# A change to a kernel

A Trainium2 kernel in raw Bass. Each change is traced through the code before it is run; then its result is given, and at the end why.

## The inputs

From the reference program:

~~~python
D_MODEL = 1024
BATCH = 1
SEQ = 2048
DEPTH = 1
DEC_BATCH = 1
DEC_SEQ = 64
PAST_LEN = 512
CHUNK = 64
EPS = 1e-6
NEG_INF = -1e30
A_HEADS = 8
A_KV_HEADS = 2
A_HEAD_DIM = 64
A_GROUP = A_HEADS // A_KV_HEADS
A_WIDTH = A_HEADS * A_HEAD_DIM
A_KV_WIDTH = A_KV_HEADS * A_HEAD_DIM
WINDOW = 128
WIN_CHUNKS = WINDOW // CHUNK
ROPE_DIM = A_HEAD_DIM // 4
ROPE_THETA = 500000.0
ATTN_SCALE = A_HEAD_DIM ** -0.5
B_HEADS = 4
B_KEY_DIM = 128
B_VAL_DIM = 128
B_KEY_WIDTH = B_HEADS * B_KEY_DIM
B_WIDTH = B_HEADS * B_VAL_DIM
COL_SIZES = (A_WIDTH, A_KV_WIDTH, A_KV_WIDTH, A_WIDTH,
             B_KEY_WIDTH, B_KEY_WIDTH, B_WIDTH, B_WIDTH,
             D_MODEL, D_MODEL)
W_IN_COLS = (A_WIDTH + 2 * A_KV_WIDTH + A_WIDTH + 2 * B_KEY_WIDTH
             + 2 * B_WIDTH + 2 * D_MODEL)
kernel_name = 'hybrid_swa_sink_hgrn2_gated_merge_stream_step'
_drawn_inputs = setup_inputs
def setup_inputs(seed: int = 0) -> dict:
    key = jax.random.key(seed)
    ks = jax.random.split(key, 16)
    f32 = jnp.float32
    nrm = jax.random.normal
    return {
        'x_prompt': nrm(ks[0], (BATCH, SEQ, D_MODEL), f32),
        'x_sample': nrm(ks[1], (DEC_BATCH, DEC_SEQ, D_MODEL), f32),
        'cache_attn_k': nrm(ks[2], (DEPTH, DEC_BATCH, WINDOW, A_KV_HEADS, A_HEAD_DIM), f32),
        'cache_attn_v': nrm(ks[3], (DEPTH, DEC_BATCH, WINDOW, A_KV_HEADS, A_HEAD_DIM), f32),
        'state_hgrn': 0.5 * nrm(ks[4], (DEPTH, DEC_BATCH, B_HEADS, B_KEY_DIM, B_VAL_DIM), f32),
        'norm_gain': 1.0 + 0.01 * nrm(ks[5], (DEPTH, D_MODEL), f32),
        'w_in': nrm(ks[6], (DEPTH, D_MODEL, W_IN_COLS), f32) * D_MODEL ** -0.5,
        'attn_sinks': 0.5 * nrm(ks[7], (DEPTH, A_HEADS), f32),
        'hgrn_lb_logits': 0.1 * nrm(ks[8], (DEPTH + 1, B_KEY_WIDTH), f32),
        'hgrn_norm_gain': 1.0 + 0.01 * nrm(ks[9], (DEPTH, B_WIDTH), f32),
        'w_branch_a': nrm(ks[10], (DEPTH, A_WIDTH, D_MODEL), f32) * A_WIDTH ** -0.5,
        'w_branch_b': nrm(ks[11], (DEPTH, B_WIDTH, D_MODEL), f32) * B_WIDTH ** -0.5,
        'w_out': nrm(ks[12], (DEPTH, D_MODEL, D_MODEL), f32) * D_MODEL ** -0.5,
        'final_norm_gain': 1.0 + 0.01 * nrm(ks[13], (D_MODEL,), f32),
    }
def setup_inputs(seed=0):
    import zlib
    import numpy as np
    out = dict(_drawn_inputs(seed))
    spreads = {}
    factors = {'norm_gain': 5.022, 'attn_sinks': 8.0, 'hgrn_norm_gain': 8.0, 'final_norm_gain': 5.483}
    for name, (base, spread) in spreads.items():
        noise = np.random.default_rng([zlib.crc32(name.encode()), seed]).standard_normal(out[name].shape)
        drawn = base * np.exp(spread * noise) if base else spread * noise
        out[name] = __import__('jax').numpy.asarray(drawn.astype(out[name].dtype))
    for name, factor in factors.items():
        out[name] = (out[name] * factor).astype(out[name].dtype)
    return out
~~~

## The kernel

This version passes the check below. Parts that the changes do not touch are left out, as marked.

~~~python
from contextlib import ExitStack
import concourse.mybir as mybir
F32 = mybir.dt.float32
F32R = mybir.dt.float32r
BF16 = mybir.dt.bfloat16
I32 = mybir.dt.int32
ACT = mybir.ActivationFunctionType
ALU = mybir.AluOpType
AX = mybir.AxisListType
P = 128
D_MODEL = 1024
SEQ, DEC_SEQ = 2048, 64
CHUNK = 64
EPS = 1e-6
NEG_INF = -1e30
WINDOW = 128
HEAD_DIM = 64
A_KV = 2
A_GROUP = 4
ATTN_SCALE = HEAD_DIM ** -0.5
ROPE_DIM = HEAD_DIM // 4
ROPE_THETA = 500000.0
PAST_LEN = 512
B_HEADS = 4
CHUNKS = (SEQ + DEC_SEQ) // CHUNK
GROUPS = 3
NCH = CHUNKS // GROUPS
T = NCH * CHUNK
SUBS = [(0, 5), (5, NCH)]
HALF = max(b - a for a, b in SUBS) * CHUNK
KT = D_MODEL // P
TILES = [(i * P, min(P, T - i * P)) for i in range((T + P - 1) // P)]
# ... lines 33 to 55 stand in the diff
def steps(last):
    out = []
# ... lines 58 to 61 left out
    def recurrence(n, h):
        return [(k[:-1], h, int(k[-1])) for k in hgrn[n]] if h >= 0 else []
# ... lines 64 to 70 left out
    for n, half in list(enumerate(heads))[2:]:
# ... lines 72 to 74 left out
        parts = [[t for t in chunk if 0 <= t[1] < NCH], [("evac", *half)], recurrence(i, h - 1)]
# ... lines 76 to 79 left out
        if i == 4:
            out.append(("keys", h, 0))
        if i == 0 and h >= 2:
# ... lines 83 to 95 stand in the diff
        out.append(("out", p // 4, p % 4))
    return out
def banks(step):
    kind, a, b = step
    return {"v_win": [7 - a], "k_win": [4], "scores": [3, 4], "probs_t": [5], "attend": [6],
            "kend_t": [7 - b], "v_t": [7 - b], "scores_b": [7 - 2 * b], "update": [3, 4, 5, 6, 7],
            "read_out": [7 - b], "sum_sq": [7 - 2 * b], "x_sum": [6 + a]}.get(kind, [])
def plan(last):
# ... lines 104 to 111 stand in the diff
            bs = banks(s) if s[0] != "evac" else []
        place[s] = bs
        for b in bs:
# ... lines 115 to 122 left out
def program(nc, x, x_t, w, cache_k, cache_v, state, norm_gain, sinks, lb_logits, hgrn_gain, final_gain,
# ... lines 124 to 127 left out
    top = [base]
    def sb(name, shape, dt=F32, at=None):
        size = 2 if dt == BF16 else 4
        for n in shape[1:]:
            size *= n
        size = (size + 31) // 32 * 32
        if at is None:
            at = top[0]
            top[0] += size
        return nc.alloc_sbuf_tensor_at(name, shape, dt, offset=at), at, at + size
    def own(name, shape, dt=F32, at=None):
        return sb(name, shape, dt, at)[0]
    x_hi = own("x_hi", [P, KT, T], F32R)
    x_lo, at_x_lo, _ = sb("x_lo", [P, KT, T], F32R)
    x_raw = own("x_raw", [P, KT, T], F32, at_x_lo)
    ga_hi, at_ga_hi, _ = sb("ga_hi", [P, NCH, A_GROUP, CHUNK], F32R)
    gb_hi, at_gb_hi, _ = sb("gb_hi", [P, B_HEADS, T], F32R)
    ga_lo, at_ga_lo, _ = sb("ga_lo", [P, NCH, A_GROUP, CHUNK], F32R)
    gb_lo, at_gb_lo, _ = sb("gb_lo", [P, B_HEADS, T], F32R)
    q_rot = own("q_rot", [P, NCH, A_GROUP, CHUNK], F32, at_ga_hi)
    attn_o = own("attn_o", [P, NCH, A_GROUP, CHUNK], F32, at_ga_lo)
# ... lines 149 to 166 stand in the diff
    decay = own("decay", [P, B_HEADS, NCH])
    gain, gain_b = own("gain", [P, KT]), own("gain_b", [P, B_HEADS])
    sink, neg_sink = own("sink", [P, 4]), own("neg_sink", [P, 4])
    lb, one_lb, logit = own("lb", [P, 4]), own("one_lb", [P, 4]), own("logit", [P, 2, 4])
    eps, pad, root = own("eps", [P, 1]), own("pad", [P, 1]), own("root", [P, 1])
    amask, keep = own("amask", [P, 1]), own("keep", [P, 1], I32)
    rmax, nmax, sarg = own("rmax", [P, 2, 4]), own("nmax", [P, 2, 4]), own("sarg", [P, 2, 4])
# ... lines 174 to 209 stand in the diff
    read = [nc.alloc_semaphore(f"bank{b}_read") for b in range(8)]
    sem = nc.alloc_semaphore
    w_landed = [sem(f"w_landed{s}") for s in range(SLOTS)]
    w_high, w_split = sem("w_high"), sem("w_split")
    piece_used = sem("piece_used")
    consts_in, consts_made = sem("consts_in"), sem("consts_made")
    lb_max, lb_exp, lb_made = sem("lb_max"), sem("lb_exp"), sem("lb_made")
    rope_in, flags_in = sem("rope_in"), sem("flags_in")
    k_roped, q_roped, raw_free = sem("k_roped"), sem("q_roped"), sem("raw_free")
    windows_out = sem("windows_out")
# ... lines 220 to 226 stand in the diff
    ob_copied, finished, gated_a = sem("ob_copied"), sem("finished"), sem("gated_a")
    merged = sem("merged")
    x_landed = [[sem(f"x_landed{s}{q}") for q in range(4)] for s in range(2)]
    x_squared, x_added, x_summed = [[sem(f"{n}{s}") for s in range(2)]
                                    for n in ("x_squared", "x_added", "x_summed")]
    x_scaled, x_high, x_split = sem("x_scaled"), sem("x_high"), sem("x_split")
    gain_in, logit_in = sem("gain_in"), sem("logit_in")
    res_in = [sem(f"res_in{i}") for i in range(NT)]
    summed, y_root, y_made, y_out = sem("summed"), sem("y_root"), sem("y_made"), sem("y_out")
    act_step, dve_step = sem("act_step"), sem("dve_step")
# ... lines 237 to 240 left out
    def wait_full(eng, g, last, step, b):
        eng.wait_ge(full[b], use(g, last, step, b) + 1)
    def wait_read(eng, g, last, step, b):
        eng.wait_ge(read[b], START + use(g, last, step, b) + 1)
    def wait_block_read(eng, g, last, name):
# ... lines 246 to 248 left out
        wait_read(eng, g, last, halves[1], bank_of(last, halves[1]))
    def wait_bank_free(eng, g, last, step, b):
        eng.wait_ge(read[b], START + use(g, last, step, b))
    def bank_of(last, step):
        return PLAN[last][1][step][0]
    def sub(s):
# ... lines 255 to 265 stand in the diff
        body(GROUPS - 1, True)
    def add_squares(eng, s, gn):
        n = sub(s)[1] - sub(s)[0]
        v = x_acc[:, s, :, 0:n]
        for q in range(1, 4):
            eng.wait_ge(x_squared[s], 4 * gn + q + 1)
            eng.tensor_tensor(v, v, x_sq[:, (3 * s + q - 1) % 2, :, 0:n], ALU.add).then_inc(x_added[s], 1)
            eng.wait_ge(x_added[s], 3 * gn + q)
        eng.tensor_tensor(v[:, 0], v[:, 0], v[:, 1], ALU.add).then_inc(x_summed[s], 1)
    block = ctx.enter_context(nc.Block())
    @block.sync
# ... lines 277 to 291 stand in the diff
                k = slice(2 * q, 2 * q + 2)
                sp.dma_start(x_raw[:, k, lo:hi], x_t[g, :, k, lo:hi]).then_inc(x_landed[s][q], 16)
        fetch_x(0, 0)
        sp.dma_start(gain[:], norm_gain).then_inc(gain_in, 16)
        load_block(0, 0, False)
        fetch_x(0, 1)
# ... lines 298 to 323 stand in the diff
                        sp.dma_start(res[0:n, i, :], x[g, t0:t0 + n, :]).then_inc(res_in[i], 16)
            if not last:
                for b in range(SLOTS):
                    load_block(g + 1, b, True)
            for i, (t0, n) in enumerate(TILES):
                sp.wait_ge(y_made, NT * g + i + 1)
                sp.dma_start(y[g, t0:t0 + n, :], res[0:n, i, :]).then_inc(y_out, 16)
        groups(sp, body)
        sp.wait_ge(y_out, START + 16 * NT * GROUPS)
        sp.wait_ge(windows_out, 16 * 4 * GROUPS)
        sp.wait_ge(first_out, START + 16 * B_HEADS * GROUPS)
        sp.wait_ge(last_out, START + 16 * B_HEADS * GROUPS)
# ... lines 336 to 351 stand in the diff
                    low(g + 1, b)
        low(0, 0)
# ... lines 354 to 358 left out
    def _(act):
        links = [0]
        def link(ins):
            links[0] += 1
            ins.then_inc(act_step, 1)
            act.wait_ge(act_step, links[0])
# ... lines 365 to 371 stand in the diff
            n = hi - lo
            if kind == "x_square":
                for q in range(4):
                    act.wait_ge(x_landed[s][q], 16 * (gn + 1))
                    dst = x_acc[:, s, :, 0:n]
                    if q:
                        k = 3 * s + q - 1
                        dst = x_sq[:, k % 2, :, 0:n]
# ... lines 380 to 397 left out
        for step in X_STEPS:
# ... lines 399 to 404 left out
        def body(g, last):
            act.sem_clear(act_step)
# ... lines 407 to 416 stand in the diff
                if kind == "evac":
                    step = ("proj", a, s)
# ... lines 419 to 504 left out
                elif kind == "read_out":
# ... lines 506 to 516 left out
                    if s == 1:
                        for r in range(2):
                            wait_read(act, g, last, ("read_out", a, r), 7 - r)
                        act.activation(sq_hi[:], sq[:], ACT.Copy).then_inc(sq_high, 1)
                elif kind == "sum_sq":
                    b = banks(step)[0]
                    lo, hi = (0, 512) if s == 0 else (512, T)
# ... lines 524 to 541 stand in the diff
                    ahead(f"wo{a}{s}")
                    if (a, s) == (1, 3) and not last:
# ... lines 544 to 556 left out
    def _(dve):
        links = [0]
        def link(ins):
            links[0] += 1
            ins.then_inc(dve_step, 1)
            dve.wait_ge(dve_step, links[0])
# ... lines 563 to 596 left out
        dve.tensor_tensor(logit[:], logit[:], lb[:, None, :].broadcast_to([P, 2, 4]),
                          ALU.subtract).then_inc(lb_max, 1)
# ... lines 599 to 601 left out
        link(dve.tensor_tensor(lb[:], lb[:], logit[:, 0, :], ALU.mult))
        link(dve.tensor_scalar(one_lb[:], lb[:], -1.0, 1.0, ALU.mult, ALU.add))
# ... lines 604 to 616 stand in the diff
                                     in1=fgain[0:n, :], op0=ALU.mult, op1=ALU.mult).then_inc(y_made, 1)
        def rotate(dst, first):
# ... lines 619 to 624 left out
        def body(g, last):
            dve.sem_clear(dve_step)
            links[0] = 0
            for step in steps(last):
# ... lines 629 to 773 left out
                elif kind == "finish":
# ... lines 775 to 777 left out
                    dve.wait_ge(ob_copied, 2 * (B_HEADS * g + h + 1))
                    wait_block_read(dve, g, last, f"bg{h}")
                    link(dve.reciprocal(rs[:], rs[:]))
                    link(dve.scalar_tensor_tensor(out=ob[:], in0=ob[:], scalar=gain_b[:, h:h + 1], in1=rs[:],
# ... lines 782 to 807 stand in the diff
                        r = res[0:n, i, 512 * a:512 * a + 512]
                        wait_full(dve, g, last, ("out", a, 0), b)
                        dve.wait_ge(res_in[i], 16 * (g + 1))
                        dve.tensor_tensor(r, r, pb[b][0:n, :], ALU.add).then_inc(read[b], 1)
# ... lines 812 to 815 left out
                                final_norm(g, i - 2)
                elif kind.startswith("x_"):
                    prepare_x(step, g, g + 1, last)
            for i in range(NT - 2 if last else 0, NT):
                final_norm(g, i)
# ... lines 821 to 830 stand in the diff
                lo, hi = sub(s)
# ... lines 832 to 834 left out
                pe.matmul(pb[b][:, 0:hi - lo], ones[:], x_acc[:, s, 0, 0:hi - lo],
                          start=True, stop=True).then_inc(full[b], 1)
        pe.wait_ge(consts_made, 1)
        for step in X_STEPS:
            prepare_x(step, None, 0, False)
# ... lines 840 to 851 stand in the diff
                            pe.wait_ge(x_split, 8 * g + 4 * s + k // 2 + 1)
# ... lines 853 to 865 stand in the diff
                            pe.wait_ge(finished, START + B_HEADS * (g + 1))
                    wait_bank_free(pe, g, last, step, bank)
                    for k in range(4):
                        if kind == "ya":
                            out = pb[bank][:, 0:hi - lo].rearrange("p (c t) -> p c t", t=CHUNK)
                            m_h, m_l = ga_hi[:, c0:c1, k, :], ga_lo[:, c0:c1, k, :]
                        else:
                            out = pb[bank][:, 0:hi - lo]
                            m_h, m_l = gb_hi[:, k, lo:hi], gb_lo[:, k, lo:hi]
                        kk = k + 4 * (kind == "yb")
                        ins = three_pass(out, w_hi[SLOT[b]][:, kk, :], w_lo[SLOT[b]][:, kk, :],
                                         m_h, m_l, k == 0, k == 3)
                    ins.then_inc(full[bank], 1)
# ... lines 879 to 885 stand in the diff
                    wait_bank_free(pe, g, last, step, bank)
                    for i, c in enumerate(cs):
                        ins = pe.transpose(pb[bank][:, i * P:(i + 1) * P], v_t[:, c * CHUNK:c * CHUNK + P], ident[:])
                    ins.then_inc(full[bank], 1)
                elif kind == "k_win":
                    pe.wait_ge(k_roped, g + 1)
                    wait_bank_free(pe, g, last, step, 4)
                    for i, c in enumerate((0, NCH - 1)):
                        ins = pe.transpose(pb[4][:, i * P:(i + 1) * P], k_rot[:, c * CHUNK:c * CHUNK + P], ident[:])
# ... lines 895 to 978 left out
                elif kind == "sum_sq":
                    b = banks(step)[0]
                    lo, hi = (0, 512) if s == 0 else (512, T)
                    pe.wait_ge(sq_split, B_HEADS * g + a + 1)
                    wait_bank_free(pe, g, last, step, b)
                    pe.matmul(pb[b][:, 0:hi - lo], ones_r[:], sq_hi[:, lo:hi], start=True, stop=False)
                    pe.matmul(pb[b][:, 0:hi - lo], ones_r[:], sq_lo[:, lo:hi],
# ... lines 986 to 992 stand in the diff
                    wl = w_lo[SLOT[b]][:].rearrange("p k c -> p (k c)")
                    for i, (t0, n) in enumerate(TILES):
# ... lines 995 to 1013 left out
    half = ROPE_DIM // 2
    inv = np.power(np.float32(ROPE_THETA), -np.arange(half, dtype=np.float32) * np.float32(2.0 / ROPE_DIM))
    pos = np.concatenate([PAST_LEN + np.arange(DEC_SEQ), np.arange(SEQ)]).astype(np.float32)
    ang = (inv.astype(np.float32)[:, None] * pos[None, :]).astype(np.float32).astype(np.float64)
    cos = np.ones((HEAD_DIM, pos.size), np.float32)
    sin = np.zeros((HEAD_DIM, pos.size), np.float32)
# ... lines 1020 to 1053 left out
    old = WINDOW - CHUNK
# ... lines 1055 to 1058 left out
    sinks = i["attn_sinks"][0][(col // 2) * A_GROUP + 2 * (col % 2) + j]
    cos, sin = rope_tables()
    tok = np.arange(P)
    causal = ((tok[:, None] <= tok[None, :]) & (tok[:, None] // CHUNK == tok[None, :] // CHUNK))
    first = np.zeros((GROUPS, P, 1), np.float32)
    first[0] = NEG_INF
# ... lines 1065 to 1100 left out
~~~

## The check

Each version is built for the chip and then run in the instruction-level simulator with its race detector on. The run must end, and the outputs must be finite and agree with the reference within bounds. A version can fail by a data race, a semaphore race, a deadlock, NaN or inf, wrong values, a read of memory that it has not written, or a refusal by the build. The simulator fills memory that was never written with NaN and refuses most reads of bytes that still belong to an earlier tile.

## Change 1, to the kernel above

~~~diff
--- before.py
+++ after.py
@@ -33,23 +33,45 @@
 NT = len(TILES)
 MERGES = D_MODEL // P
 START = 16
-BLOCKS = (["ak", "av", "bf0"] + [f"aq{j}" for j in range(A_GROUP)]
-          + [f"{n}{h}" for h in range(B_HEADS) for n in ("bf", "bq", "bi", "bg")][1:]
-          + [f"ag{j}" for j in range(A_GROUP)]
-          + [f"{n}{j}" for j in range(MERGES) for n in ("ma", "mb", "wab")]
+HT = T // 2
+PLAIN = (["ak", "av", "bf0"] + [f"aq{j}" for j in range(A_GROUP)]
+         + [f"{n}{h}" for h in range(B_HEADS) for n in ("bf", "bq", "bi", "bg")][1:]
+         + [f"ag{j}" for j in range(A_GROUP)])
+GATES = [f"{n}{j}" for n in ("ma", "mb") for j in range(MERGES)]
+BLOCKS = (PLAIN + GATES + [f"wab{j}" for j in range(MERGES)]
           + [f"wo{hf}{kp}" for hf in range(2) for kp in range(KT // 2)])
-NB = len(BLOCKS)
+NB, NP = len(BLOCKS), len(PLAIN)
 BLOCK = {n: b for b, n in enumerate(BLOCKS)}
 SLOTS = 4
-SKIP = [BLOCK[f"mb{j}"] for j in range(-(-NB // SLOTS) * SLOTS - NB)]
-SLOT = [(b + sum(b >= k for k in SKIP)) % SLOTS for b in range(NB)]
-def before(b):
-    older = [c for c in range(b) if SLOT[c] == SLOT[b]]
-    return (older[-1], 0) if older else (max(c for c in range(NB) if SLOT[c] == SLOT[b]), 1)
+PAIRS = len(GATES) // 2
+OPS = []
+for pair in range(PAIRS):
+    OPS += [("a11", pair)] + [("s4", pair - 1)] * (pair > 0)
+    OPS += [(n, pair) for n in ("a22", "a12", "s3", "s2", "s1")]
+OPS.append(("s4", PAIRS - 1))
+NO = len(OPS)
+OP = {o: n for n, o in enumerate(OPS)}
+OP_BANK = {"a11": 0, "a12": 0, "a22": 1, "s3": 2, "s2": 3, "s1": 4, "s4": 4}
+RING, AHEAD = 6, 5
+RING_SLOT = [3, 0, 1]
+RAW_SLOT = 2
+UNITS = NB - 2 * PAIRS + NO
+SLOT = {b: b % SLOTS for b in range(NP)}
+SLOT |= {BLOCK[f"wab{j}"]: (2, 0, 1, 3, 0, 1, 2, 3)[j] for j in range(MERGES)}
+SLOT |= {BLOCK[f"wo{i // 4}{i % 4}"]: i % SLOTS for i in range(KT)}
+def unit(b):
+    return b if b < NP else b - 2 * PAIRS + NO
+def op_unit(n):
+    return NP + n
+def place(n):
+    return RING_SLOT[n % RING // 2], n % 2
+def older(b):
+    had = [c for c in SLOT if SLOT[c] == SLOT[b]]
+    return (had[had.index(b) - 1], 0) if had[0] != b else (had[-1], 1)
 def nth_in_slot(b):
-    return sum(SLOT[c] == SLOT[b] for c in range(b))
+    return sum(SLOT[c] == SLOT[b] for c in SLOT if c < b)
 FIRST = 3
-PER_SLOT = [sum(s == k for s in SLOT) for k in range(SLOTS)]
+PER_SLOT = [sum(s == k for s in SLOT.values()) for k in range(SLOTS)]
 X_STEPS = [("x_square", 0, 0), ("x_sum", 0, 0), ("x_square", 1, 0), ("x_split", 0, 0),
            ("x_sum", 1, 0), ("x_split", 1, 0)]
 OUT_BANKS = [3, 4, 5, 0, 1, 2]
@@ -83,13 +105,17 @@
             out.append(("finish", h - 2, 0))
     gates = [(f"ag{j}", s) for j in range(A_GROUP) for s in range(2)]
     for n, half in enumerate(gates):
-        parts = [("evac", *half)], recurrence(n, B_HEADS - 1)
+        parts = [("evac", *half)], recurrence(n, B_HEADS - 1) if n < 4 else []
         out += [("proj", *half)] + (parts[1] + parts[0] if n == 1 else parts[0] + parts[1])
-        if n == 4:
-            out.append(("finish", B_HEADS - 2, 0))
-    out.append(("finish", B_HEADS - 1, 0))
+        out += {1: [("t_mix", 0, 0)], 2: [("t_mix", 1, 0)], 3: [("t_high", 0, 0)], 4: [("finish", B_HEADS - 2, 0)],
+                5: [("prep", 0, 0), ("prep", 1, 0)], 7: [("prep", 2, 0), ("prep", 3, 0)]}.get(n, [])
+    out += [("t_last", 0, 0), ("prep", 4, 0)]
+    for n in range(NO):
+        out += [("prep", n + AHEAD, 0)] * (n + AHEAD < NO) + [("prod", n, 0)]
+        out += {1: recurrence(5, B_HEADS - 1), 6: recurrence(7, B_HEADS - 1), 8: [("finish", B_HEADS - 1, 0)],
+                NO - 3: [("fetch", 0, 0)], NO - 1: [("fetch", 1, 0), ("refill", 0, 0)]}.get(n, [])
     for j in range(MERGES):
-        out += [(n, j, s) for n in ("ma", "mb", "ya", "yb") for s in range(2)]
+        out += [(n, j, s) for n in ("ya", "yb") for s in range(2)]
     for p in range(KT):
         if not last:
             out += {0: X_STEPS[:1], 1: X_STEPS[1:2], 2: X_STEPS[2:4], 4: X_STEPS[4:]}.get(p, [])
@@ -104,8 +130,10 @@
     count, use, proj = [0] * 8, {}, 0
     place = {}
     for s in steps(last):
-        if s[0] in ("proj", "ma", "mb", "ya", "yb"):
+        if s[0] in ("proj", "ya", "yb"):
             bs, proj = [proj % 3], proj + 1
+        elif s[0] == "prod":
+            bs = [OP_BANK[OPS[s[1]][0]]]
         elif s[0] == "out":
             bs = OUT_BANKS if s[2] == 0 else []
         else:
@@ -149,18 +177,19 @@
     q_dec = own("q_dec", [P, B_HEADS, T], F32, at_gb_hi)
     gate_b = own("gate_b", [P, B_HEADS, T], F32, at_gb_lo)
     res = own("res", [P, NT, D_MODEL], F32, at_ga_hi)
-    w_hi, w_lo, w_raw = [], [], []
+    w_hi, w_lo, w_raw, w_at = [], [], [], []
     for s in range(SLOTS):
-        w_hi.append(own(f"w_hi{s}", [P, KT, P], F32R))
+        t, at, _ = sb(f"w_hi{s}", [P, KT, P], F32R)
+        w_hi.append(t)
+        w_at.append(at)
         t, at, _ = sb(f"w_lo{s}", [P, KT, P], F32R)
         w_lo.append(t)
         w_raw.append(own(f"w_raw{s}", [P, KT, P], F32, at))
-    fgain = own("fgain", [P, D_MODEL])
+    raw_1 = own("raw_1", [P, KT, P], F32, w_at[RAW_SLOT])
+    raw_2 = w_raw[RAW_SLOT]
     ident, ones = own("ident", [P, P]), own("ones", [P, P])
     ones_r = own("ones_r", [P, P], F32R)
     caus = own("caus", [P, P], I32)
-    start_f = own("start_f", [P, T])
-    end_one = own("end_one", [P, T], BF16)
     carry_s = own("carry_s", [P, B_HEADS, P])
     carry_k, carry_v = own("carry_k", [P, CHUNK]), own("carry_v", [P, CHUNK])
     s_first = own("s_first", [P, P])
@@ -174,36 +203,49 @@
     psum_, esink, rden = own("psum_", [P, 2, 4]), own("esink", [P, 2, 4]), own("rden", [P, 2, 4])
     yss = own("yss", [P, NT])
     region = top[0]
-    f, _, _ = sb("f", [P, T + 1])
-    prod, rev, inv = own("prod", [P, T]), own("rev", [P, T]), own("inv", [P, T])
-    keyb = own("keyb", [P, T])
-    vb = own("vb", [P, T])
-    kend_tok, v_tok, sc_t = own("kend_tok", [P, NT, P]), own("v_tok", [P, NT, P]), own("sc_t", [P, NT, P])
+    kend_tok = own("kend_tok", [P, NT, P])
+    rev, inv, keyb, vb = own("rev", [P, T]), own("inv", [P, T]), own("keyb", [P, T]), own("vb", [P, T])
+    v_tok, sc_t = own("v_tok", [P, NT, P]), own("sc_t", [P, NT, P])
     st = own("st", [P, NCH, P])
+    f, at_f, _ = sb("f", [P, T + 1])
+    prod = own("prod", [P, T])
     sq, at_sq, _ = sb("sq", [P, T])
     sq_lo = own("sq_lo", [P, T], F32R, at_sq)
     sq_hi, rs, ob = own("sq_hi", [P, T], F32R), own("rs", [P, T]), own("ob", [P, T])
+    t_one = own("t_one", [P, 4, HT], F32, at_f)
     merged_bytes = 2 * MERGES * T * 4
     assert top[0] - region <= merged_bytes, (top[0] - region, merged_bytes)
     top[0] = region + merged_bytes
-    m_hi = own("m_hi", [P, MERGES, T], F32R, region)
-    m_lo = own("m_lo", [P, MERGES, T], F32R, region + merged_bytes // 2)
+    sig = own("sig", [P, 2, MERGES, T], F32, region)
+    m_lo = own("m_lo", [P, MERGES, T], F32R, region)
+    m_hi = own("m_hi", [P, MERGES, T], F32R, region + merged_bytes // 2)
     attn_at = top[0]
-    k_rot, v_t = own("k_rot", [P, T + CHUNK]), own("v_t", [P, T + CHUNK])
-    v_win = own("v_win", [P, NCH, P])
+    k_rot = own("k_rot", [P, T + CHUNK])
+    swap = own("swap", [P, T])
     probs = own("probs", [P, 2, 4, P])
     probs_t = own("probs_t", [P, 4, P])
+    v_win = own("v_win", [P, NCH, P])
     k_win = own("k_win", [P, 2, P])
-    swap, raw = own("swap", [P, T]), own("raw", [P, T])
-    attn_end = top[0]
+    v_t, _, attn_end = sb("v_t", [P, T + CHUNK])
+    cos, sin = own("cos", [P, T]), own("sin", [P, T])
+    start_f = own("start_f", [P, T])
+    end_one = own("end_one", [P, T], BF16)
+    tables_end = top[0]
     top[0] = attn_at
-    sig_a, sig_b = own("sig_a", [P, T]), own("sig_b", [P, T])
-    scratch = own("scratch", [P, D_MODEL])
+    fgain = own("fgain", [P, D_MODEL])
     x_acc = own("x_acc", [P, 2, 2, HALF])
     x_sq = own("x_sq", [P, 2, 2, HALF])
-    assert top[0] <= attn_end, (top[0], attn_end)
-    top[0] = attn_end
-    cos, sin = own("cos", [P, T]), own("sin", [P, T])
+    assert top[0] <= attn_end - 4 * (T + CHUNK), (top[0], attn_end)
+    top[0] = attn_at
+    t_hi, at_t_hi, _ = sb("t_hi", [P, 3, 4, HT], F32R)
+    t_lo, at_t_lo, _ = sb("t_lo", [P, 3, 4, HT], F32R)
+    t_top = own("t_top", [P, 3, 4, HT], F32, at_t_hi)
+    t_sum = own("t_sum", [P, 3, 4, HT], F32, at_t_lo)
+    assert top[0] >= tables_end
+    u_sum, at_u, _ = sb("u_sum", [P, 2, HT])
+    v_sum = own("v_sum", [P, HT])
+    raw = own("raw", [P, T], F32, at_u)
+    scratch = own("scratch", [P, D_MODEL], F32, at_u)
     assert top[0] <= nc.sbuf_usable_end, (top[0], nc.sbuf_usable_end)
     pb = [nc.alloc_psum_tensor(f"bank{b}", [P, 512], F32) for b in range(8)]
     full = [nc.alloc_semaphore(f"bank{b}_full") for b in range(8)]
@@ -220,7 +262,12 @@
     carried = sem("carried")
     row_max, probs_exp, probs_norm = sem("row_max"), sem("probs_exp"), sem("probs_norm")
     f_used, keys_made = sem("f_used"), sem("keys_made")
-    sig_made = sem("sig_made")
+    sig_made, gates_made = sem("sig_made"), sem("gates_made")
+    raw_in = [sem(f"raw_in{q}") for q in range(4)]
+    s_made = sem("s_made")
+    t_back, t_made, t_high, t_split, t_one_low = (sem("t_back"), sem("t_made"), sem("t_high"), sem("t_split"),
+                                                  sem("t_one_low"))
+    fgain_in = sem("fgain_in")
     sq_high, sq_split = sem("sq_high"), sem("sq_split")
     first_made, first_out, last_made, last_out = (sem("first_made"), sem("first_out"),
                                                   sem("last_made"), sem("last_out"))
@@ -255,11 +302,24 @@
         return SUBS[s][0] * CHUNK, SUBS[s][1] * CHUNK
     def last_step_of(b):
         n = BLOCKS[b]
-        if n.startswith("wab"):
-            return ("yb", int(n[3:]), 1)
-        if n[:2] in ("ma", "mb"):
-            return (n[:2], int(n[2:]), 1)
-        return ("proj", n, 1)
+        return ("yb", int(n[3:]), 1) if n.startswith("wab") else ("proj", n, 1)
+    def wait_op_done(eng, g, last, n):
+        step = ("prod", n, 0)
+        wait_full(eng, g, last, step, bank_of(last, step))
+    def wait_ring(eng, g, last, n):
+        if n >= RING:
+            wait_op_done(eng, g, last, n - RING)
+        else:
+            step = ("proj", PLAIN[NP - 3 + n // 2], 1)
+            wait_full(eng, g, last, step, bank_of(last, step))
+    def ring_half(tiles, n):
+        s, h = place(n)
+        return tiles[s][:, 4 * h:4 * h + 4, :]
+    def op_source(n):
+        return {"a11": raw_1[:, 0:4, :], "a12": raw_1[:, 4:8, :], "a22": raw_2[:, 4:8, :], "s1": raw_2[:, 0:4, :],
+                "s4": raw_1[:, 4:8, :]}.get(OPS[n][0], ring_half(w_raw, n))
+    def split_count(g, n):
+        return UNITS * g + op_unit(n) + 1
     def groups(eng, body):
         with eng.Fori(0, GROUPS - 1) as g:
             body(g, False)
@@ -277,15 +337,37 @@
     def _(sp):
         def load_block(g, b, slots_wait, last=False):
             if slots_wait:
-                c, back = before(b)
+                c, back = older(b)
                 gg = g - back
-                if BLOCKS[c].startswith("wo"):
+                if BLOCKS[b] == "wab0":
+                    sp.wait_ge(w_split, split_count(g, OP["s1", PAIRS - 1]))
+                elif BLOCKS[b] in ("wab1", "wab2", "wab3"):
+                    wait_op_done(sp, g, last, {"wab1": NO - 5, "wab2": NO - 3, "wab3": NO - 1}[BLOCKS[b]])
+                elif BLOCKS[c].startswith("wo"):
                     hf, kp = int(BLOCKS[c][2]), int(BLOCKS[c][3])
                     sp.wait_ge(piece_used, 8 * gg + 4 * hf + kp + 1)
                 else:
                     s = last_step_of(c)
                     wait_full(sp, gg, last, s, bank_of(last, s))
             sp.dma_start(w_raw[SLOT[b]][:], w[b]).then_inc(w_landed[SLOT[b]], 16)
+        def load_pair(g, p, last):
+            b = NP + 2 * p
+            if p == 0:
+                step = ("proj", PLAIN[NP - 4], 1)
+                wait_full(sp, g, last, step, bank_of(last, step))
+            else:
+                sp.wait_ge(s_made, 4 * (PAIRS * g + p))
+            sp.dma_start(raw_1[:, 0:4, :], w[b, :, 0:4, :]).then_inc(raw_in[0], 16)
+            sp.dma_start(raw_2[:, 4:8, :], w[b + 1, :, 4:8, :]).then_inc(raw_in[3], 16)
+            if p:
+                sp.wait_ge(w_split, split_count(g, OP["s1", p - 1]))
+            sp.dma_start(raw_2[:, 0:4, :], w[b + 1, :, 0:4, :]).then_inc(raw_in[2], 16)
+            if p:
+                sp.wait_ge(w_split, split_count(g, OP["s4", p - 1]))
+            sp.dma_start(raw_1[:, 4:8, :], w[b, :, 4:8, :]).then_inc(raw_in[1], 16)
+        def load_tables(g):
+            sp.dma_start(cos[:], rope_cos[g]).then_inc(rope_in, 16)
+            sp.dma_start(sin[:], rope_sin[g]).then_inc(rope_in, 16)
         def fetch_x(g, s):
             lo, hi = sub(s)
             for q in range(4):
@@ -298,26 +380,30 @@
         load_block(0, 1, False)
         load_block(0, 2, False)
         for t, a in ((carry_k, cache_k), (carry_v, cache_v), (ident, identity), (caus, causal),
-                     (gain_b, hgrn_gain), (sink, sinks), (carry_s, state),
-                     (fgain, final_gain)):
+                     (gain_b, hgrn_gain), (sink, sinks), (carry_s, state)):
             sp.dma_start(t[:], a).then_inc(consts_in, 16)
         load_block(0, 3, False)
+        load_tables(0)
         def body(g, last):
-            sp.wait_ge(q_roped, START + A_GROUP * g)
-            sp.dma_start(cos[:], rope_cos[g]).then_inc(rope_in, 16)
-            sp.dma_start(sin[:], rope_sin[g]).then_inc(rope_in, 16)
             sp.wait_ge(row_max, START + NCH * g)
             sp.dma_start(amask[:], first_mask[g]).then_inc(flags_in, 16)
             sp.wait_ge(last_made, START + B_HEADS * g)
             sp.dma_start(keep[:], keep_state[g]).then_inc(flags_in, 16)
-            for b in range(SLOTS, NB):
+            for b in range(SLOTS, NP):
                 load_block(g, b, True, last)
-                if b == NB - 6 and not last:
-                    s = ("mb", MERGES - 1, 1)
-                    wait_full(sp, g, last, s, bank_of(last, s))
-                    fetch_x(g + 1, 0)
-                    fetch_x(g + 1, 1)
-                if b == NB - 5:
+            for p in range(PAIRS):
+                load_pair(g, p, last)
+            for j in range(MERGES):
+                load_block(g, BLOCK[f"wab{j}"], True, last)
+                if j == 3:
+                    sp.dma_start(fgain[:], final_gain).then_inc(fgain_in, 16)
+                    if not last:
+                        fetch_x(g + 1, 0)
+                        fetch_x(g + 1, 1)
+                        load_tables(g + 1)
+            for i in range(KT):
+                load_block(g, BLOCK[f"wo{i // 4}{i % 4}"], True, last)
+                if i == 3:
                     s = ("yb", MERGES - 1, 1)
                     wait_full(sp, g, last, s, bank_of(last, s))
                     for i, (t0, n) in enumerate(TILES):
@@ -336,16 +422,44 @@
     @block.gpsimd
     def _(pool):
         for signal in (*read, raw_free, f_used, finished, merged, gated_a, first_out, last_out, y_out,
-                       row_max, q_roped, last_made):
+                       row_max, last_made, q_roped):
             pool.sem_inc(signal, START)
         def low(g, b):
             s = SLOT[b]
-            pool.wait_ge(w_high, NB * g + b + 1)
+            pool.wait_ge(w_high, UNITS * g + unit(b) + 1)
             pool.tensor_tensor(w_lo[s][:], w_raw[s][:], w_hi[s][:].bitcast(F32), ALU.subtract).then_inc(w_split, 1)
+        def op_low(g, n):
+            pool.wait_ge(w_high, split_count(g, n))
+            pool.tensor_tensor(ring_half(w_lo, n), op_source(n), ring_half(w_hi, n).bitcast(F32),
+                               ALU.subtract).then_inc(w_split, 1)
+        def x_back(dst, k, t):
+            v = slice(4 * k, 4 * k + 4), slice(HT * t, HT * t + HT)
+            pool.tensor_tensor(dst, x_hi[:, v[0], v[1]].bitcast(F32), x_lo[:, v[0], v[1]].bitcast(F32),
+                               ALU.add).then_inc(t_back, 1)
         def body(g, last):
-            for b in range(FIRST, NB):
+            for b in range(FIRST, NP):
                 low(g, b)
-                if b == NB - 5 and not last:
+                if b == NP - 4:
+                    wait_read(pool, g, last, ("attend", NCH - 1, 0), 6)
+                    pool.wait_ge(windows_out, 16 * 4 * (g + 1))
+                    pool.wait_ge(f_used, START + B_HEADS * (g + 1))
+                    x_back(t_sum[:, 2], 1, 1)
+                    x_back(t_top[:, 0], 0, 1)
+                if b == NP - 3:
+                    x_back(t_top[:, 1], 0, 0)
+                    x_back(t_sum[:, 1], 1, 0)
+            for n in range(NO):
+                if n == 2:
+                    for i, q in enumerate((0, 1, 2)):
+                        pool.wait_ge(t_high, 4 * g + i + 1)
+                        pool.tensor_tensor(t_lo[:, q], t_sum[:, q], t_hi[:, q].bitcast(F32),
+                                           ALU.subtract).then_inc(t_split, 1)
+                op_low(g, n)
+            for j in range(MERGES):
+                low(g, BLOCK[f"wab{j}"])
+            for i in range(KT):
+                low(g, BLOCK[f"wo{i // 4}{i % 4}"])
+                if i == 3 and not last:
                     add_squares(pool, 1, g + 1)
             if not last:
                 for b in range(FIRST):
@@ -365,7 +479,17 @@
         def high(g, b):
             s = SLOT[b]
             act.wait_ge(w_landed[s], 16 * (PER_SLOT[s] * g + nth_in_slot(b) + 1))
+            if BLOCKS[b] == "wab0":
+                act.wait_ge(w_split, split_count(g, NO - 1))
             act.activation(w_hi[s][:], w_raw[s][:], ACT.Copy).then_inc(w_high, 1)
+        def op_high(g, last, n):
+            op, p = OPS[n]
+            wait_ring(act, g, last, n)
+            if op in ("a11", "a12", "a22"):
+                act.wait_ge(raw_in[{"a11": 0, "a12": 1, "a22": 3}[op]], 16 * (PAIRS * g + p + 1))
+            else:
+                act.wait_ge(s_made, 4 * (PAIRS * g + p) + (1 if op == "s3" else 4))
+            act.activation(ring_half(w_hi, n), op_source(n), ACT.Copy).then_inc(w_high, 1)
         def prepare_x(step, g, gn, last):
             kind, s, _ = step
             lo, hi = sub(s)
@@ -407,10 +531,10 @@
             links[0] = 0
             def ahead(n):
                 b = BLOCK[n] + 2
-                if b < NB:
+                if b < NP or BLOCK[n] >= NP and b < NB:
                     if b >= FIRST:
                         high(g, b)
-                elif not last:
+                elif b >= NB and not last:
                     high(g + 1, b - NB)
             for step in steps(last):
                 kind, a, s = step
@@ -524,18 +648,37 @@
                     wait_full(act, g, last, step, b)
                     act.activation(rs[:, lo:hi], pb[b][:, 0:hi - lo], ACT.Sqrt, scale=1.0 / P,
                                    bias=eps[:]).then_inc(read[b], 1)
-                elif kind in ("ma", "mb"):
-                    if s == 0:
-                        ahead(f"{kind}{a}")
+                elif kind == "t_high":
+                    for i, (q, made) in enumerate(((0, 2), (1, 4), (2, 4))):
+                        act.wait_ge(t_made, 4 * g + made)
+                        act.activation(t_hi[:, q], t_sum[:, q], ACT.Copy).then_inc(t_high, 1)
+                elif kind == "t_last":
+                    done = ("proj", PLAIN[-1], 1)
+                    wait_full(act, g, last, done, bank_of(last, done))
+                    act.activation(x_hi[:, 0:4, HT:T], t_one[:], ACT.Copy).then_inc(t_high, 1)
+                elif kind == "prep":
+                    op_high(g, last, a)
+                elif kind == "fetch":
+                    high(g, BLOCK[f"wab{a}"])
+                elif kind == "prod":
+                    op, p = OPS[a]
                     bank = bank_of(last, step)
-                    lo, hi = sub(s)
-                    dst = sig_a if kind == "ma" else sig_b
-                    wait_full(act, g, last, step, bank)
-                    if kind == "ma" and s == 0:
-                        act.wait_ge(merged, START + 2 * MERGES * g + 2 * a)
-                        if a == 0:
-                            act.wait_ge(windows_out, 16 * 4 * (g + 1))
-                    act.activation(dst[:, lo:hi], pb[bank][:, 0:hi - lo], ACT.Sigmoid).then_inc(read[bank], 1)
+                    br, j = p // (PAIRS // 2), 2 * (p % (PAIRS // 2))
+                    if op == "a11":
+                        wait_full(act, g, last, step, bank)
+                        if p == 0:
+                            act.wait_ge(gated_a, START + 2 * A_GROUP * (g + 1))
+                        if p == PAIRS // 2:
+                            act.wait_ge(finished, START + B_HEADS * (g + 1))
+                        act.activation(u_sum[:, p % 2, :], pb[bank][:, 0:HT], ACT.Copy).then_inc(read[bank], 1)
+                    elif op == "a12":
+                        wait_full(act, g, last, step, bank)
+                        act.activation(sig[:, br, j, 0:HT], pb[bank][:, 0:HT], ACT.Sigmoid).then_inc(read[bank], 1)
+                    elif op in ("s2", "s1", "s4"):
+                        mixed = ("prod", OP["a22", p], 0) if op == "s2" else step
+                        wait_read(act, g, last, mixed, bank_of(last, mixed))
+                        v = sig[:, br, j, HT:T] if op == "s4" else sig[:, br, j + 1, (HT if op == "s1" else 0):][:, 0:HT]
+                        act.activation(v, v, ACT.Sigmoid).then_inc(gates_made, 1)
                 elif kind == "ya" and s == 0:
                     ahead(f"wab{a}")
                 elif kind == "out":
@@ -604,13 +747,14 @@
         dve.wait_ge(gain_in, 16)
         for step in X_STEPS:
             prepare_x(step, None, 0, False)
-        dve.wait_ge(consts_in, 16 * 8)
+        dve.wait_ge(consts_in, 16 * 7)
         link(dve.tensor_scalar(neg_sink[:], sink[:], -1.0, None, ALU.mult))
         def split(hi, lo, val):
             link(dve.tensor_copy(hi, val))
             return dve.tensor_tensor(lo, val, hi.bitcast(F32), ALU.subtract)
         def final_norm(g, i):
             n = TILES[i][1]
+            dve.wait_ge(fgain_in, 16 * (g + 1))
             dve.wait_ge(y_root, NT * g + i + 1)
             link(dve.reciprocal(yss[0:n, i:i + 1], yss[0:n, i:i + 1]))
             dve.scalar_tensor_tensor(out=res[0:n, i, :], in0=res[0:n, i, :], scalar=yss[0:n, i:i + 1],
@@ -782,26 +926,85 @@
                                                   op0=ALU.mult, op1=ALU.mult))
                     link(dve.tensor_tensor(ob[:], ob[:], gate_b[:, h, :], ALU.mult))
                     split(gb_hi[:, h, :], gb_lo[:, h, :], ob[:]).then_inc(finished, 1)
+                elif kind == "t_mix" and a == 0:
+                    dve.wait_ge(t_back, 4 * g + 3)
+                    dve.tensor_tensor(t_one[:], t_top[:, 0], t_top[:, 1], ALU.subtract).then_inc(t_made, 1)
+                    dve.tensor_tensor(t_sum[:, 0], t_sum[:, 2], t_top[:, 0], ALU.subtract).then_inc(t_made, 1)
+                elif kind == "t_mix":
+                    dve.wait_ge(t_back, 4 * g + 4)
+                    dve.wait_ge(t_made, 4 * g + 2)
+                    dve.tensor_tensor(t_sum[:, 2], t_sum[:, 2], t_one[:], ALU.subtract).then_inc(t_made, 1)
+                    dve.wait_ge(t_made, 4 * g + 3)
+                    dve.tensor_tensor(t_sum[:, 1], t_sum[:, 1], t_sum[:, 2], ALU.subtract).then_inc(t_made, 1)
+                elif kind == "t_last":
+                    dve.wait_ge(t_high, 4 * g + 4)
+                    dve.tensor_tensor(x_lo[:, 0:4, HT:T], t_one[:], x_hi[:, 0:4, HT:T].bitcast(F32),
+                                      ALU.subtract).then_inc(t_one_low, 1)
+                elif kind == "prep" and OPS[a][0] == "s3":
+                    n, p = a, OPS[a][1]
+                    wait_ring(dve, g, last, n)
+                    dve.wait_ge(raw_in[0], 16 * (PAIRS * g + p + 1))
+                    dve.wait_ge(raw_in[2], 16 * (PAIRS * g + p + 1))
+                    dve.tensor_tensor(ring_half(w_raw, n), raw_1[:, 0:4, :], raw_2[:, 0:4, :],
+                                      ALU.subtract).then_inc(s_made, 1)
+                elif kind == "prep" and OPS[a][0] == "s2":
+                    n, p = a, OPS[a][1]
+                    made = 4 * (PAIRS * g + p)
+                    dve.wait_ge(raw_in[3], 16 * (PAIRS * g + p + 1))
+                    dve.wait_ge(s_made, made + 1)
+                    dve.tensor_tensor(raw_2[:, 0:4, :], raw_2[:, 0:4, :], raw_2[:, 4:8, :], ALU.add).then_inc(s_made, 1)
+                    wait_ring(dve, g, last, n)
+                    dve.wait_ge(s_made, made + 2)
+                    dve.tensor_tensor(ring_half(w_raw, n), raw_2[:, 0:4, :], raw_1[:, 0:4, :],
+                                      ALU.subtract).then_inc(s_made, 1)
+                    dve.wait_ge(s_made, made + 3)
+                    dve.wait_ge(w_split, split_count(g, OP["a12", p]))
+                    dve.tensor_tensor(raw_1[:, 4:8, :], raw_1[:, 4:8, :], ring_half(w_raw, n),
+                                      ALU.subtract).then_inc(s_made, 1)
+                elif kind == "prod" and OPS[a][0] in ("s2", "s1", "s4"):
+                    op, p = OPS[a]
+                    br, j = p // (PAIRS // 2), 2 * (p % (PAIRS // 2))
+                    u = u_sum[:, p % 2, :]
+                    def take(dst, add, of):
+                        at = ("prod", OP[of, p], 0)
+                        b = bank_of(last, at)
+                        wait_full(dve, g, last, at, b)
+                        dve.tensor_tensor(dst, add, pb[b][:, 0:HT], ALU.add).then_inc(read[b], 1)
+                        if of in ("s2", "s3"):
+                            wait_read(dve, g, last, at, b)
+                    if op == "s2":
+                        wait_read(dve, g, last, ("prod", OP["a11", p], 0), 0)
+                        take(u, u, "s2")
+                        take(v_sum[:], u, "s3")
+                        take(sig[:, br, j + 1, 0:HT], v_sum[:], "a22")
+                    elif op == "s1":
+                        take(sig[:, br, j + 1, HT:T], v_sum[:], "s1")
+                    else:
+                        take(sig[:, br, j, HT:T], u, "s4")
+                elif kind == "refill" and not last:
+                    wait_op_done(dve, g, last, NO - 1)
+                    dve.memset(start_f[:], 0.0)
+                    link(dve.memset(end_one[:], 0.0))
+                    link(dve.memset(end_one[:, CHUNK - 1:T:CHUNK], 1.0))
                 elif kind == "ya":
                     bank = bank_of(last, step)
                     lo, hi = sub(s)
+                    v = sig[:, 0, a, lo:hi]
                     wait_full(dve, g, last, step, bank)
-                    wait_read(dve, g, last, ("ma", a, s), bank_of(last, ("ma", a, s)))
-                    dve.tensor_tensor(sig_a[:, lo:hi], sig_a[:, lo:hi], pb[bank][:, 0:hi - lo],
-                                      ALU.mult).then_inc(read[bank], 1)
+                    if a % 2 == 0 and s == 0:
+                        n = sum(o[0] in ("s2", "s1", "s4") for o in OPS[:OP["s4", PAIRS // 2 + a // 2] + 1])
+                        dve.wait_ge(gates_made, 3 * PAIRS * g + n)
+                    dve.tensor_tensor(v, v, pb[bank][:, 0:hi - lo], ALU.mult).then_inc(read[bank], 1)
                 elif kind == "yb":
                     bank = bank_of(last, step)
                     lo, hi = sub(s)
+                    va, vv = sig[:, 0, a, lo:hi], sig[:, 1, a, lo:hi]
                     wait_full(dve, g, last, step, bank)
-                    wait_read(dve, g, last, ("mb", a, s), bank_of(last, ("mb", a, s)))
-                    dve.tensor_tensor(sig_b[:, lo:hi], sig_b[:, lo:hi], pb[bank][:, 0:hi - lo],
-                                      ALU.mult).then_inc(read[bank], 1)
+                    dve.tensor_tensor(vv, vv, pb[bank][:, 0:hi - lo], ALU.mult).then_inc(read[bank], 1)
                     wait_read(dve, g, last, step, bank)
                     wait_read(dve, g, last, ("ya", a, s), bank_of(last, ("ya", a, s)))
-                    link(dve.tensor_tensor(sig_a[:, lo:hi], sig_a[:, lo:hi], sig_b[:, lo:hi], ALU.add))
-                    if a == 0 and s == 0:
-                        dve.wait_ge(finished, START + B_HEADS * (g + 1))
-                    split(m_hi[:, a, lo:hi], m_lo[:, a, lo:hi], sig_a[:, lo:hi]).then_inc(merged, 1)
+                    link(dve.tensor_tensor(va, va, vv, ALU.add))
+                    split(m_hi[:, a, lo:hi], m_lo[:, a, lo:hi], va).then_inc(merged, 1)
                 elif kind == "out" and s == 3:
                     for i, (t0, n) in enumerate(TILES):
                         b = OUT_BANKS[i]
@@ -821,10 +1024,17 @@
         groups(dve, body)
     @block.tensor
     def _(pe):
-        def three_pass(out, w_h, w_l, m_h, m_l, first, last_of_bank):
-            pe.matmul(out, w_h, m_h, start=first, stop=False)
-            pe.matmul(out, w_h, m_l, start=False, stop=False)
-            return pe.matmul(out, w_l, m_h, start=False, stop=last_of_bank)
+        def three_pass(out, w_h, w_l, m_h, m_l, first, last_of_bank, **more):
+            pe.matmul(out, w_h, m_h, start=first, stop=False, **more)
+            pe.matmul(out, w_h, m_l, start=False, stop=False, **more)
+            return pe.matmul(out, w_l, m_h, start=False, stop=last_of_bank, **more)
+        def x_side(op, k):
+            old = {"a11": (0, 0), "a12": (4, 0), "s1": (0, HT), "s4": (4, HT)}
+            if op in old:
+                k0, t0 = old[op]
+                return [t[:, k0 + k, t0:t0 + HT] for t in (x_hi, x_lo)]
+            q = {"s3": 0, "a22": 1, "s2": 2}[op]
+            return [t[:, q, k, :] for t in (t_hi, t_lo)]
         def prepare_x(step, g, gn, last):
             kind, s, _ = step
             if kind == "x_sum":
@@ -840,12 +1050,12 @@
         def body(g, last):
             for step in steps(last):
                 kind, a, s = step
-                if kind == "proj" or kind in ("ma", "mb"):
-                    b = BLOCK[a if kind == "proj" else f"{kind}{a}"]
+                if kind == "proj":
+                    b = BLOCK[a]
                     bank = bank_of(last, step)
                     lo, hi = sub(s)
                     if s == 0:
-                        pe.wait_ge(w_split, NB * g + b + 1)
+                        pe.wait_ge(w_split, UNITS * g + unit(b) + 1)
                     wait_bank_free(pe, g, last, step, bank)
                     for k in range(KT):
                         if a == "ak" and k % 2 == 0:
@@ -853,13 +1063,28 @@
                         ins = three_pass(pb[bank][:, 0:hi - lo], w_hi[SLOT[b]][:, k, :], w_lo[SLOT[b]][:, k, :],
                                          x_hi[:, k, lo:hi], x_lo[:, k, lo:hi], k == 0, k == KT - 1)
                     ins.then_inc(full[bank], 1)
+                elif kind == "prod":
+                    op, p = OPS[a]
+                    bank = bank_of(last, step)
+                    half, row = place(a)[0], 4 * place(a)[1]
+                    pe.wait_ge(w_split, split_count(g, a))
+                    if p == 0 and op in ("s3", "a22", "s2"):
+                        pe.wait_ge(t_split, 3 * g + {"s3": 1, "a22": 2, "s2": 3}[op])
+                    if p == 0 and op == "s1":
+                        pe.wait_ge(t_one_low, g + 1)
+                    wait_bank_free(pe, g, last, step, bank)
+                    for k in range(4):
+                        ins = three_pass(pb[bank][:, 0:HT], w_hi[half][:, row + k, :], w_lo[half][:, row + k, :],
+                                         *x_side(op, k), k == 0 and op not in ("a12", "s4"), k == 3,
+                                         skip_group_check=True)
+                    ins.then_inc(full[bank], 1)
                 elif kind in ("ya", "yb"):
                     b = BLOCK[f"wab{a}"]
                     bank = bank_of(last, step)
                     lo, hi = sub(s)
                     c0, c1 = SUBS[s]
                     if s == 0:
-                        pe.wait_ge(w_split, NB * g + b + 1)
+                        pe.wait_ge(w_split, UNITS * g + unit(b) + 1)
                         if kind == "ya":
                             pe.wait_ge(gated_a, START + 2 * A_GROUP * (g + 1))
                         else:
@@ -879,7 +1104,7 @@
                 elif kind == "v_win":
                     cs = range(4 * a, min(4 * a + 4, NCH))
                     if a == 0:
-                        pe.wait_ge(consts_in, 16 * 8)
+                        pe.wait_ge(consts_in, 16 * 7)
                         pe.wait_ge(carried, g + 1)
                         wait_block_read(pe, g, last, "av")
                     bank = banks(step)[0]
@@ -986,7 +1211,7 @@
                               start=False, stop=True).then_inc(full[b], 1)
                 elif kind == "out":
                     b = BLOCK[f"wo{a}{s}"]
-                    pe.wait_ge(w_split, NB * g + b + 1)
+                    pe.wait_ge(w_split, UNITS * g + unit(b) + 1)
                     if a == 0:
                         pe.wait_ge(merged, START + 2 * MERGES * g + 4 * (s + 1))
                     wh = w_hi[SLOT[b]][:].rearrange("p k c -> p (k c)")
~~~

### Trace

**Step 1. Inventory, in diff order.**
- Constants: HT=352; PLAIN 26 blocks, GATES 16, NB=58; PAIRS=8, NO=56, UNITS=98. SLOT becomes a dict; OP_BANK, `place`, `older` and `unit` are new.
- `steps`/`plan`: `t_mix`, `t_high`, `t_last`, `prep`, `prod`, `fetch`, `refill` replace ma/mb.
- SBUF: `raw_1` on w_hi[2], `raw_2` on w_raw[2]; `t_one` on f/prod; `sig` under m_lo/m_hi; `t_hi`/`t_lo` over attention tiles and tables; `u_sum`, `v_sum`, `raw`, `scratch` share bytes.
- Semaphores: gates_made, raw_in[4], s_made, t_*, fgain_in.
- SP: `load_pair`, `load_tables`, later fgain load, earlier fetch_x; the consts count becomes 7.
- Pool: `op_low`, `x_back`, t_split. ACT: `op_high`, t_high, sigmoids. DVE: t_mix, S-sums, `take`, refill, ya/yb. PE: `prod`, `x_side`.

**Step 2. Is the seven-product algebra right?** With A11=w[b,0:4], A12=w[b,4:8], A21 and A22 from b+1, DVE forms S3=A11−A21, S1=A21+A22, S2=S1−A11, S4=A12−S2. On x: t_one=B12−B11=T1, t_sum0=B22−B12=T3, t_sum2=B22−T1=T2, t_sum1=B21−T2=−T4. `take` gives u=A11·B11+S2·T2, v=u+S3·T3, C21=v+A22·(−T4), C22=v+S1·T1. `s4` uses x[4:8,HT:] and leaves S1·T1+S4·B22 in bank 4; adding u gives C12. Bank 0 after a12 holds C11. All four blocks and the signs agree.

**Step 3. Does PSUM accumulation survive a read in between?** a12 and s4 issue with start=False after a11 and s1 have set the bits. The Trainium skill's PSUM page says engine reads leave the bits alone and permits a synchronised read of a partial sum. `wait_bank_free` makes a12 wait for ACT's copy of a11, and s4 for DVE's take of s1. Between s1,p and s4,p comes only a11,p+1 (bank 0), plus recurrence(7) after n=6. read_out uses 7/6, sum_sq 7/5; an `update` could name 4, and hgrn is left out. The printed lines show no bank 4 use there.

**Step 4. Op order and ring.** Pair 0 is indices 0–5, a11,1 is 6, s4,0 is 7; pair 7 runs 48, 50–55. n=0,1 use slot 3 and wait for PLAIN[23] (23%4=3); n=2,3 use slot 0 and block 24; n=4,5 use slot 1 and block 25. n≥6 waits for prod n−6. `prep n+5` precedes prod n, so n−6 has always been issued already. Middle trip n=11 (s2,1): waits for prod 5, prepared before prod 6. Last, 55 waits for 49 and is prepared before 50.

**Step 5. Can raw halves be overwritten early?** raw_1[0:4] and raw_2[4:8] reload after s_made=4(8g+p). The fourth increment follows `wait_ge(w_split, ... a12)`, which covers a11 and a22. raw_2[0:4] waits for the s1 split, raw_1[4:8] for the s4 split. S4 overwrites A12 after a12's split. Pool's in-place low of S2 must not precede DVE's read for S4: ACT's high of s2 needs s_made+4, which closes it. Each raw_in sem has one DMA in flight, since its previous count was consumed before the reissue.

**Step 6. First cycle check at prep 4.** DVE needs split a12,0; Pool at n=2 needs t_high 1–3; ACT issued these at `t_high` after t_made 4; DVE made those after t_back 4; Pool issued x_back after low(22) and low(23). Pool's wait for attend NCH−1 and f_used sits after low(22), and gates insert no attend, so PE reaches them without block 23. f_used's increment is left out. DVE's t_last needs t_high 4, issued by ACT before prep 4. No cycle shows.

**Step 7. Handover to wab/wo.** wab0 lands in raw_2 after split s1,7; its high into raw_1's bytes waits for split 55. At `fetch` after prod 53, prep 55 has already been issued. wab1 waits for 51 (slot 0), wab2 for 53 (slot 1), wab3 for 55 (slot 3), the last users of each. PER_SLOT is 11,11,10,10; `older` returns wo10..wo13 for the next group's blocks 0–3. Highs run in unit order: `ahead` stops at NP and resumes at wab2.

**Step 8. Bytes of the work region.** kend_tok 0–3072, rev, inv, keyb, vb to 14336, v_tok and sc_t to 20480, st to 26112, f to 28960, prod to 31776. t_one needs 5632 from 26112, ending at 31744. The first sig write (a12,0) hits 0–1408 of kend_tok. PE has issued recurrence(5) by then; recurrence(7) comes later, and whether it holds an update is in the left-out hgrn. Pairs 1–3 write past 5632 only after n=6, ending at 22528; branch 1 waits through ACT's `finished` before reaching sq, rs and ob. t_one dies at t_one_low, before pair 4.

**Step 9. Bytes of the attention region.** v_t ends at 21760, cos/sin at 27392, end_one at 31616; t_hi/t_lo end at 33792, u/v at 38016. scratch ends at 37888. The old counterpart with fgain, start_f and end_one was 38528, so the total shrinks by 512 bytes. x_sq ends at 16384, under the asserted 18688.

**Step 10. Are destroyed tables restored?** t_sum1/2 cover cos, sin, start_f and end_one. SP reloads cos/sin and fgain after wab3's wait for op 55; DVE refills the other two after the same op. x_back waits for the last attend's read, windows_out and f_used. Initial start_f contents are left out; zeros are what the refill restores. fgain 0–4096 overlaps k_rot and 1 KiB of swap. DVE's final_norm precedes its own later rotates in order; another engine writing k_rot early would sit in left-out lines.

**Step 11. In-place x change.** ACT writes x_hi[0:4,HT:T] after proj ag3,1 is full; Pool's earlier read completed before t_made. PE waits for t_one_low before s1,0, and no earlier product reads that quarter. Fetch_x comes after op 55.

**Step 12. u_sum, v_sum and sigmoids.** DVE waits for a11's read before reading u and again after s2 and s3. The p%2 half is reused at a11,p+2, after ACT passed s4,p's read wait. ACT's in-place sigmoids wait for the take. ya on even a waits for gates_made through s4 of pair 4+a//2, covering both branches; a12's sigmoid precedes on ACT's FIFO.

**Step 13. Merge overlay.** m_lo[a] is sig[0,a] and m_hi[a] is sig[1,a]. The add is linked before `split` copies va over vv, then the lo part is taken in place. Each a touches only its own bytes.

**Step 14. Weighing.** No printed line fails. The riskiest new access is sig over kend_tok at a12,0 with bank 4 held open across recurrence(7); PE program order and the full-bank wait close it if the last updates precede. The forecast is a pass, with residual doubt on the hidden recurrence table and f_used.

Verdict before the run: it passes the check (chance of passing: 77 in 100).

### Result

The version failed with a data race.

~~~text
RaceCondition: Single-core race (core 0)
WRITE(k_rot_121) without proper synchronization with prior op READ(fgain_132) which is DVE instruction #549, but this WRITE is only synchronized with DVE instructions through #548.
Prior Instruction I-5632 : DVE TensorScalarPtr wait:S[dve_step]>=218 out=[dt.float32@res_60_set+5120:[[6144, 64], [1, 1024]]] in=[dt.float32@res_60_set+5120:[[6144, 64], [1, 1024]], dt.float32@yss_101_set+5:[[6, 64], [1, 1]], dt.float32@fgain_132_set:[[1024, 64], [1, 1024]]] op0=AluOpType.mult reverse0=False op1=AluOpType.mult reverse1=False apply_transpose=False is_tensor_scalar_addr=False is_scalar_tensor_tensor=True is_tensor_tensor_scan=False negate_second_output=False  update:S[y_made]++1
Current Instruction I-3739 : DVE TensorCopy wait:S[rope_in]>=R[DVE_tmp_3736] out=[dt.float32@k_rot_121_set:[[768, 128], [1, 64]]] in=[dt.float32@carry_k_79_set:[[64, 128], [1, 64]]]  update:S[dve_step]++1
~~~

## Trying a fix

The message pairs DVE's read of fgain in `final_norm` with DVE's copy of carry_k into k_rot. The res offset 5120 and the 64 rows mark tile 5. Change 1 set this off by placing fgain (bytes 0 to 4096 of the attention region) over k_rot (bytes 0 to 3072). The read is DVE instruction #549 and signals only y_made. The copy is synchronized only through #548, so queue order, on which step 10 relied, does not order it. DVE must wait for its own last y_made count before the next group. Waiting at the end of `body` also covers swap, which shares bytes 3072 to 4096, wherever DVE writes it. After each group the count is NT * (g + 1).

~~~diff
--- before.py
+++ after.py
@@ -1022,4 +1022,5 @@
             for i in range(NT - 2 if last else 0, NT):
                 final_norm(g, i)
+            dve.wait_ge(y_made, NT * (g + 1))
         groups(dve, body)
     @block.tensor
~~~

Every group makes six y_made increments, all issued by DVE before the new wait, so the wait can be met and adds no cycle. It puts #549 before every DVE write of the next group. No bytes move. What remains is a second fault in the carry from group to group: raw over scratch on ACT, or a refilled table whose first contents are left out. The printed waits make both unlikely, so a pass is expected. Chance of passing: 80 in 100.

The patched version passed the check.

The pass confirms that the named pair was the fault and that nothing the check catches lay behind it, though the patched version was not run on a chip. The patch cures it: DVE waits for the completion of the read. It gives up any overlap of the last norm with DVE's next group. In the last group the wait has no later DVE write to protect. The forecast's doubts rested partly on left-out lines, and none showed.

## Why change 1 failed

The deciding rule comes from the message: DVE program order alone does not order a write after an earlier DVE read. Before the change `fgain` had bytes of its own, so no order was needed.

On a chip the outcome is unclear. The Trainium skill's VectorE page measures a same-engine read-after-write as unsafe, which is another hazard. Harm looks unlikely: the overwritten columns are the first 64 of 1024 streamed.

The trace in hindsight. Step 10 had the right bytes, "fgain 0–4096 overlaps k_rot and 1 KiB of swap", and then closed them with "DVE's final_norm precedes its own later rotates in order". That took queue order for completion order and quoted no wait. The printed `final_norm` links its reciprocal but not its last instruction, and no printed DVE line of the failing version waits on `y_made`.

The step also looked for danger only from "another engine writing k_rot early", though it named DVE itself as a writer. Step 14 repeated the miss by ranking `sig` over `kend_tok` as the riskiest access and leaving out the `fgain` overlay.

The byte sums of steps 8 and 9 recount correctly. Step 10's "t_sum1/2 cover cos, sin, start_f and end_one" is slightly short: `t_sum[:, 0]` ends at 22528 and `cos` starts at 21760, so the first 768 bytes of `cos` lie under `t_sum[:, 0]`. The reload of `cos` restores them as well.

To carry over. When a constant that was read only from private bytes is overlaid on a tile of the next loop trip, find the semaphore that its last reader increments and check that the next writer is ordered after that reader, by its own wait, through a chain of waits or, where both are on one engine, by an explicit drain, even when both are on VectorE.
